# Reordering the attention units group by group, with matching gate fill slots, bias buffers and DMA scratch size

A Trainium2 kernel in Tile, reviewed for correctness before it was run.

## The reference

~~~python
import math
import jax
import jax.numpy as jnp
from jax import lax
import numpy as np
D_MODEL = 1024
BATCH = 1
SEQ = 2048
DEPTH = 1
HEAD_DIM = 64
A_Q_HEADS = 8
A_KV_HEADS = 2
A_WINDOW = 128
B_GROUPS = ((128, 1), (512, 4), (2048, 16))
B_HEADS_PER_GROUP = 8
A_WIDTH = A_Q_HEADS * HEAD_DIM
B_WIDTH = B_HEADS_PER_GROUP * HEAD_DIM
N_BRANCHES = 2
N_BUCKETS = 32
MAX_DISTANCE = 1024
REL_HEADS = A_Q_HEADS + len(B_GROUPS) * B_HEADS_PER_GROUP
PROJ_SIZES = (A_WIDTH, A_KV_HEADS * HEAD_DIM, A_KV_HEADS * HEAD_DIM,
              len(B_GROUPS) * B_WIDTH, len(B_GROUPS) * B_WIDTH, len(B_GROUPS) * B_WIDTH,
              A_WIDTH, B_WIDTH, N_BRANCHES * D_MODEL)
IN_WIDTH = sum(PROJ_SIZES)
EPS = 1e-6
NEG_INF = -1e30
kernel_name = "hybrid_gated_window_dilated_attention_block"
def rms_norm(x, gain):
    xf = x.astype(jnp.float32)
    y = xf * lax.rsqrt(jnp.mean(xf * xf, axis=-1, keepdims=True) + EPS)
    return (y * gain.astype(jnp.float32)).astype(x.dtype)
def t5_bucket(rel):
    half = N_BUCKETS // 2
    max_exact = half // 2
    ret = (rel > 0).astype(jnp.int32) * half
    n = jnp.abs(rel)
    nf = jnp.maximum(n, max_exact).astype(jnp.float32)
    large = max_exact + (jnp.log(nf / max_exact) / math.log(MAX_DISTANCE / max_exact)
                         * (half - max_exact)).astype(jnp.int32)
    large = jnp.minimum(large, half - 1)
    return ret + jnp.where(n < max_exact, n, large)
def banded_attention(q, k, v, half_window, stride, bias_table, sink):
    bsz, L, H, dh = q.shape
    KV = k.shape[2]
    G = H // KV
    blk = half_window
    nb = -(-L // blk)
    Lp = nb * blk
    pad = Lp - L
    qb = jnp.pad(q, ((0, 0), (0, pad), (0, 0), (0, 0))).reshape(bsz, nb, blk, KV, G, dh)
    def windows(t):
        tp = jnp.pad(t, ((0, 0), (blk, blk + pad), (0, 0), (0, 0))).reshape(bsz, nb + 2, blk, KV, dh)
        return jnp.concatenate([tp[:, :-2], tp[:, 1:-1], tp[:, 2:]], axis=2)
    kw = windows(k)
    vw = windows(v)
    scores = jnp.einsum('bnqkgd,bnmkd->bkgnqm', qb, kw).astype(jnp.float32)
    qi = jnp.arange(blk)
    mi = jnp.arange(3 * blk)
    rel = mi[None, :] - blk - qi[:, None]
    bias = bias_table[t5_bucket(rel * stride)]
    bias = bias.transpose(2, 0, 1).reshape(KV, G, 1, blk, 3 * blk).astype(jnp.float32)
    blocks = jnp.arange(nb)[:, None, None] * blk
    qpos = blocks + qi[None, :, None]
    kpos = blocks - blk + mi[None, None, :]
    valid = (kpos >= 0) & (kpos < L) & (jnp.abs(kpos - qpos) <= half_window)
    logits = jnp.where(valid, scores + bias, NEG_INF)
    lse = jax.nn.logsumexp(logits, axis=-1)
    if sink is not None:
        lse = jnp.logaddexp(lse, sink.astype(jnp.float32).reshape(KV, G, 1, 1))
    probs = jnp.exp(logits - lse[..., None])
    out = jnp.einsum('bkgnqm,bnmkd->bnqkgd', probs.astype(v.dtype), vw)
    out = out.reshape(bsz, Lp, H, dh)[:, :L]
    lse = lse.transpose(0, 3, 4, 1, 2).reshape(bsz, Lp, H)[:, :L]
    return out, lse
def dilated_group(q, k, v, window, dilation, bias_table):
    bsz, S, H, dh = q.shape
    L = S // dilation
    def to_sub(t):
        return t.reshape(bsz, L, dilation, H, dh).transpose(0, 2, 1, 3, 4).reshape(bsz * dilation, L, H, dh)
    out, lse = banded_attention(to_sub(q), to_sub(k), to_sub(v), window // (2 * dilation),
                                dilation, bias_table, None)
    out = out.reshape(bsz, dilation, L, H, dh).transpose(0, 2, 1, 3, 4).reshape(bsz, S, H, dh)
    lse = lse.reshape(bsz, dilation, L, H).transpose(0, 2, 1, 3).reshape(bsz, S, H)
    return out, lse
def head_rms_norm(t, gain):
    return rms_norm(t, gain)
def setup_inputs(seed: int = 0) -> dict:
    key = jax.random.key(seed)
    ks = jax.random.split(key, 16)
    f32 = jnp.float32
    x = jax.random.normal(ks[0], (BATCH, SEQ, D_MODEL), f32)
    norm_gain = 1.0 + 0.02 * jax.random.normal(ks[1], (DEPTH, D_MODEL), f32)
    w_in = jax.random.normal(ks[2], (DEPTH, D_MODEL, IN_WIDTH), f32) * D_MODEL ** -0.5
    q_norm_a = 1.0 + 0.02 * jax.random.normal(ks[3], (DEPTH, HEAD_DIM), f32)
    k_norm_a = 1.0 + 0.02 * jax.random.normal(ks[4], (DEPTH, HEAD_DIM), f32)
    q_norm_b = 1.0 + 0.02 * jax.random.normal(ks[5], (DEPTH, HEAD_DIM), f32)
    k_norm_b = 1.0 + 0.02 * jax.random.normal(ks[6], (DEPTH, HEAD_DIM), f32)
    sink_a = 0.5 * jax.random.normal(ks[7], (DEPTH, A_Q_HEADS), f32)
    rel_bias = 0.5 * jax.random.normal(ks[8], (N_BUCKETS, REL_HEADS), f32)
    w_branch_a = jax.random.normal(ks[9], (DEPTH, A_WIDTH, D_MODEL), f32) * A_WIDTH ** -0.5
    w_branch_b = jax.random.normal(ks[10], (DEPTH, B_WIDTH, D_MODEL), f32) * B_WIDTH ** -0.5
    b_merge = 0.1 * jax.random.normal(ks[11], (DEPTH, N_BRANCHES, D_MODEL), f32)
    w_out = jax.random.normal(ks[12], (DEPTH, D_MODEL, D_MODEL), f32) * D_MODEL ** -0.5
    return {"x": x, "norm_gain": norm_gain, "w_in": w_in, "q_norm_a": q_norm_a,
            "k_norm_a": k_norm_a, "q_norm_b": q_norm_b, "k_norm_b": k_norm_b,
            "sink_a": sink_a, "rel_bias": rel_bias, "w_branch_a": w_branch_a,
            "w_branch_b": w_branch_b, "b_merge": b_merge, "w_out": w_out}
def reference(x, norm_gain, w_in, q_norm_a, k_norm_a, q_norm_b, k_norm_b, sink_a,
              rel_bias, w_branch_a, w_branch_b, b_merge, w_out):
    bsz, S, D = x.shape
    n_groups = len(B_GROUPS)
    scale = HEAD_DIM ** -0.5
    split_idx = [int(i) for i in np.cumsum(PROJ_SIZES)[:-1]]
    for layer in range(DEPTH):
        h = rms_norm(x, norm_gain[layer])
        proj = h @ w_in[layer]
        qa, ka, va, qb, kb, vb, ga, gb, mg = jnp.split(proj, split_idx, axis=-1)
        qa = head_rms_norm(qa.reshape(bsz, S, A_Q_HEADS, HEAD_DIM), q_norm_a[layer]) * scale
        ka = head_rms_norm(ka.reshape(bsz, S, A_KV_HEADS, HEAD_DIM), k_norm_a[layer])
        va = va.reshape(bsz, S, A_KV_HEADS, HEAD_DIM)
        ya, _ = banded_attention(qa, ka, va, A_WINDOW, 1, rel_bias[:, :A_Q_HEADS], sink_a[layer])
        ya = ya.reshape(bsz, S, A_WIDTH) * jax.nn.silu(ga)
        qb = head_rms_norm(qb.reshape(bsz, S, n_groups, B_HEADS_PER_GROUP, HEAD_DIM), q_norm_b[layer]) * scale
        kb = head_rms_norm(kb.reshape(bsz, S, n_groups, B_HEADS_PER_GROUP, HEAD_DIM), k_norm_b[layer])
        vb = vb.reshape(bsz, S, n_groups, B_HEADS_PER_GROUP, HEAD_DIM)
        outs = []
        lses = []
        for g, (window, dilation) in enumerate(B_GROUPS):
            c0 = A_Q_HEADS + g * B_HEADS_PER_GROUP
            o, l = dilated_group(qb[:, :, g], kb[:, :, g], vb[:, :, g], window, dilation,
                                 rel_bias[:, c0:c0 + B_HEADS_PER_GROUP])
            outs.append(o)
            lses.append(l)
        alpha = jax.nn.softmax(jnp.stack(lses, axis=0), axis=0)
        yb = jnp.sum(alpha[..., None].astype(x.dtype) * jnp.stack(outs, axis=0), axis=0)
        yb = yb.reshape(bsz, S, B_WIDTH) * jax.nn.silu(gb)
        br_a = ya @ w_branch_a[layer]
        br_b = yb @ w_branch_b[layer]
        gates = jax.nn.sigmoid(mg.reshape(bsz, S, N_BRANCHES, D).astype(jnp.float32)
                               + b_merge[layer].astype(jnp.float32)).astype(x.dtype)
        merged = gates[:, :, 0] * br_a + gates[:, :, 1] * br_b
        x = x + merged @ w_out[layer]
    return x
_drawn_inputs = setup_inputs
def setup_inputs(seed=0):
    import zlib
    import numpy as np
    out = dict(_drawn_inputs(seed))
    spreads = {}
    factors = {'norm_gain': 8.0,
     'q_norm_a': 8.0,
     'k_norm_a': 8.0,
     'q_norm_b': 8.0,
     'k_norm_b': 8.0,
     'sink_a': 8.0,
     'rel_bias': 3.027,
     'b_merge': 8.0}
    for name, (base, spread) in spreads.items():
        noise = np.random.default_rng([zlib.crc32(name.encode()), seed]).standard_normal(out[name].shape)
        drawn = base * np.exp(spread * noise) if base else spread * noise
        out[name] = jnp.asarray(drawn.astype(out[name].dtype))
    for name, factor in factors.items():
        out[name] = (out[name] * factor).astype(out[name].dtype)
    return out
~~~

## The kernel before

This version passed the check below.

Parts that the change does not touch are left out, as marked.

~~~python
from contextlib import ExitStack
import heapq
import numpy as np
import concourse.bass as bass
import concourse.tile as tile
from concourse import mybir
from concourse.masks import make_identity
F32 = mybir.dt.float32
F16 = mybir.dt.float16
I32 = mybir.dt.int32
U16 = mybir.dt.uint16
BF16 = mybir.dt.bfloat16
AF = mybir.ActivationFunctionType
OP = mybir.AluOpType
AX = mybir.AxisListType
PSUM = bass.MemoryType.PSUM
DRAM = bass.MemoryType.DRAM
S = 2048
D = 1024
NT = S // 128
NCH = D // 128
HD = 64
EPS = 1e-6
DIL = (1, 4, 16)
QKE = 2.0 ** -22
PSC = 2.0 ** 14
VSC = 2.0 ** -20
SX = 2.0 ** 10
SE = S + 256
DCS = (3, 1, 5, 0, 4, 2)
BCS = (0, 4, 1, 5, 2, 6, 3, 7)
def unit_order():
    us = [("A", 0, 0)]
    for p in range(4):
        us.append(("B", p, 1))
        if p == 0:
            us.append(("A", 1, 0))
        us.append(("B", p, 2))
        us.append(("B", p, 0))
    return us
UNITS = unit_order()
NU = len(UNITS)
NPAIR = 8 * NU
EVAC = (0.015, 0.025, 0.099)
NORM = (0.028, 0.136, 0.32, 0.626, 0.744, 0.904, 0.962, 1.033, 1.118)
LS = 2.887
LAGS = {'A': (-0.21, 0.002, 0.019, 0.144, 0.276, 0.337, 0.417), 'B': (-0.156, -0.001, 0.042, 0.169, 0.19, 0.379, 0.525)}
LV = {'A': 1.111, 'B': 1.829}
OUT = 0.007
B_LAST = 0.763
DRAIN = 0.8
A_MERGE = (0.085, 0.258, 0.51, 0.671, 1.503, 0.761)
B_MERGE = (-0.037, 0.133, 0.333, 0.507, 0.665, 1.053)
Y_PART = (-0.097, 0.483, 0.709, 0.893, 0.943)
Y_DMA = (-0.097, 0.45, 0.55, 1.05, 1.13, 1.2, 1.25)
Y_MAX_DMA = (0.026, 1.4, 1.45)
GATE = (-0.123, -0.064, 0.329)
W_STEP = (0.4, 0.465, 1.9, 0.445, 4.197, 0.146, 0.342)
W_MAX = (3.762, 3.892)
G_PREP = (5.907, 6.882, 7.102, 7.671, 7.712, 7.812, 7.942)
N_PREP = (6.3, 7.15, 7.753)
B_GAP = (0.4, 0.138, 0.231)
Y_FREE = 0.15
G_LATE = {11: 0.3}
Y_MAX = (0.026, 0.815, 0.839)
Y_MAX_A = (0.026, 1.9, 1.95)
X_LOAD = (15.23, 15.24, 18.98, 18.99, 23.61, 30.1, 23.62, 30.09, 30.58, 30.56, 30.55, 30.57, 33.96, 32.57, 32.55, 34.01)
X_SQ = (18.89, 18.9, 18.99, 19, 24.3, 30.11, 24.51, 30.24, 30.89, 30.62, 30.62, 30.62, 37.13, 44.55, 39.37, 40.39)
X_GROUPS = {(0,): (19.24, 19.72, False), (1,): (19.75, 19.76, False), (2, 3): (19.9, 20.54, False), (4, 5, 6, 7): (30.37, 30.48, False), (8, 9, 10, 11): (30.9, 33.71, False), (12, 13, 14, 15): (44.56, 44.57, False)}
X_PE = {0: (19.73, 'DVE', 19.74, 21.64, 21.65, 19.74, 19.88, 23.62), 1: (19.86, 'DVE', 19.87, 19.88, 21.57, 19.87, 20.18, 23.03), 2: (22.35, 'POOL', 24.76, 25.84, 26.01, 23.48, 25.57, 26.5), 3: (22.91, 'DVE', 23.58, 26.05, 27.83, 24.49, 26.48, 26.92), 4: (30.49, 'DVE', 32.46, 34.41, 34.42, 30.51, 31.01, 32.55), 5: (30.61, 'DVE', 33.39, 33.47, 38.01, 32.03, 32.32, 34.66), 6: (30.49, 'DVE', 34.23, 35.31, 36.43, 37.5, 37.74, 39.35), 7: (30.49, 'DVE', 30.88, 30.89, 31.06, 31.89, 32.12, 35.04), 10: (36.95, 'POOL', 41.96, 45.01, 49.86, 38.74, 45.56, 45.57), 13: (44.58, 'POOL', 50.78, 53.44, 61.29, 48.12, 64.82, 66.98)}
X_DMA = {8: (37.42, 37.43, 43.39, 43.4), 9: (36.06, 36.07, 39.46, 46.11), 11: (34.85, 36.01, 38.39, 38.4), 12: (45.91, 47.44, 48.36, 51.17), 14: (48.63, 56.1, 63.34, 63.35), 15: (46.56, 62.9, 60.99, 62.9)}
X_GN = 18.97
X_G = {0: [(18.9, 19.5), (18.98, 19.51), (18.99, 19.52), 20.36, 21.01, (22.18, 21.66), (24.66, 24.75)], 1: [(22.79, 23.6), (24.47, 23.69), (24.48, 24.31), 24.64, 24.67, (25.93, 25.62), (26.36, 26.13)], 2: [(34.02, 34.03), (37.02, 41.25), (44.25, 45.42), 47.43, 64.83, (67.54, 81.0), (67.55, 81.01)]}
X_W = {'ld': [32.56, 33.99, 33.97, 33.98], 'wg': [37.1, 37.13, 48.78, 36.57], 'ws': [47.23, 63.91, 63.05, 53.79], 'wsum': 66.92, 'wp': 67.32, 'wh': [71.31, 71.02, 67.33, 67.96], 'wl': [74.9, 77.74, 79.0, 70.09]}
X_BANK = {(0, 0): 's', (0, 1): 's', (1, 0): 's', (1, 1): 'pv', (2, 1): 'pv', (3, 0): 's', (3, 1): 'pv', (2, 0): 's', (4, 1): 's', (7, 0): 'pv', (7, 1): 'pv', (5, 1): 's', (4, 0): 's', (5, 0): 'pv', (6, 0): 's', (6, 1): 's', (10, 1): 's', (10, 0): 'pv', (13, 1): 's', (13, 0): 'pv'}
X_MM = ((24.96, 0, 0, (0,)), (26.37, 1, 0, (0,)), (28.74, 0, 0, (1,)), (34.42, 1, 0, (1,)), (40.35, 0, 1, (0, 1)), (40.36, 1, 1, (0, 1)), (53.58, 0, 2, (0, 1)), (63.4, 1, 2, (0, 1)), (73.93, 0, 3, (0, 1)), (74.84, 1, 3, (0, 1)))
X_EV = {(0, 0): (33.0, 34.18), (0, 1): (35.07, 38.26), (1, 0): (45.63, 45.64), (1, 1): (55.06, 62.89), (2, 0): (66.33, 66.34), (2, 1): (65.75, 65.76), (3, 0): (77.45, 77.47), (3, 1): (77.29, 86.83)}
X_WARM = ((6.01, 46), (19.8, 14), (20.47, 25))
X_END = (68.1, 71.1, 75.1)
X_TH = 1.2
T_Y = (2.0, 0.8, 1.6, 1.5, 4.0, 26.0, 0.5, 1.3, 2.1, 1.6, 2.0)
T_P = ((0, 0.0, 0.03), (1, 3.0, 50.0), (2, 56.0, 75.0), (3, 82.0, 102.0), (4, 108.5, 128.3))
T_O = ((0, 62.0, 84.0), (1, 136.4, 154.0), (2, 136.9, 164.6), (3, 183.9, 190.0))
T_G = (143.4, 174.8, 176.0, 177.4)
T_S = (2.0, 11.0, 0.85, 1.6, 0.75, 1.5, 0.9, 1.3, 0.8)
T_H = (157.4, 2.0, 0.02)
T_GATE = (0.1, 0.1, 0.9, 1.0, 1.0)
T_W = (0.3, 5.5, 1.1, 8.5, 0.9, 15.6, 16.1, 17.0, 0.9, 0.8)
T_B = (20.0, 6.5, 1.55, 0.8)
T_BR = (7.0, 0.95, 20.0, 9.0, 34.0)
T_A = (0.3, 0.2, 1.5, 0.8, 1.2)
T_M = (16.0, 14.0, 2.0, 2.0, 1.0)
T_OUT = (0.1, 0.1, 1.431, 2.0)
FILLS = ((2, None, (2, 2, 4, 5)), (3, 0, (8, 9, 10, 12)), (4, 1, (17, 18, 20, 21)), (5, 2, (24, 25, 26, 28)), (6, 3, (32, 35, 37, 38)), (7, 4, (40, 41, 42, 44)), (9, 6, (57, 59, 60, 61)), (10, 7, (64, 65, 66, 68)), (11, 10, (88, 89, 90, 92)), (8, 13, (116, 116, 118, 118)))
XT_BUFS = 14
RING = 576
KQ_COPY = 0.45
V_SLOTS = 12
PT_BUFS = 4
N_BIAS_A = 384
N_BIAS_B = 256
def block_kernel(tc, x, w_units, w_gate, w_mrg, w_brn, w_out, w_bra, gain, qkg, sink, bias_a, bias_b, b_merge, out):
    nc = tc.nc
    V = nc.vector
    A = nc.scalar
    G = nc.gpsimd
    T = nc.tensor
    es = ExitStack()
    cst = es.enter_context(tc.tile_pool(name="cst", bufs=1))
    xs = ExitStack()
    xp = xs.enter_context(tc.tile_pool(name="xp", bufs=1, side="right"))
    wp = es.enter_context(tc.tile_pool(name="wp", bufs=2))
    us = es.enter_context(tc.tile_pool(name="us", bufs=1))
    pj_p = es.enter_context(tc.tile_pool(name="pj", bufs=2, space=PSUM))
    main = ExitStack()
    sm = main.enter_context(tc.tile_pool(name="sm", bufs=2))
    ubuf = us.tile([128, 168], F32, name="ubuf")
    ucount = [0]
    def ucol():
        ucount[0] += 1
        return ubuf[:, ucount[0] - 1:ucount[0]]
    dr = es.enter_context(tc.tile_pool(name="dr", bufs=1, space=DRAM))
    done = set()
    idf = cst.tile([128, 128], F32, name="idf")
    make_identity(nc, idf[:])
    ones = cst.tile([128, 128], F32, name="ones")
    V.memset(ones[:], 1.0)
    XH = xp.tile([128, NCH, SE], F16, name="XH")
    XL = xp.tile([128, NCH, SE], F16, name="XL")
    gn = cst.tile([128, NCH], F32, name="gn")
    def pow2(mx, name):
        m = sm.tile([128, 1], F32, name="pw_m")
        V.tensor_scalar(m[:], mx, 2.0 ** -14, None, OP.max)
        p = sm.tile([128, 1], F32, name="pw_p")
        V.tensor_scalar(p[:].bitcast(I32), m[:].bitcast(I32), 0x7F800000, None, OP.bitwise_and)
        r = sm.tile([128, 1], F32, name="pw_r")
        V.reciprocal(r[:], p[:])
        s = ucol()
        inv = ucol()
        V.tensor_scalar(s[:], r[:], 2.0 ** 14, None, OP.mult)
        V.tensor_scalar(inv[:], p[:], 2.0 ** -14, None, OP.mult)
        return s, inv
    wtiles = {}
    def raw_tile():
        return wp.tile([128, NCH, 384], F32, name="wraw", bufs=1)
# ... lines 146 to 155 left out
    def w_gain(u, i):
        gains(wtiles[u][0], 2 * i, 384 if u < NU else 256)
    held = [False, True]
    def top_halves(v):
        return v.bitcast(BF16).rearrange("p (n k) -> p k n", k=2)[:, 1, :]
    def norm_sum(sq, n=4):
# ... lines 162 to 164 left out
        ps = norm_bank[0]()
        T.matmul(ps[:, 0:n], lhsT=top_halves(ones[:]), rhs=top_halves(sq), start=True, stop=True)
        return ps[:, 0:n]
    def norm_pow(ps):
        held[0] = False
        m = sm.tile([128, 1], F32, name="wm1")
        V.tensor_reduce(m[:], ps, AX.X, OP.add)
        V.tensor_scalar(m[:], m[:], 2.0 ** -28, None, OP.max)
        p = sm.tile([128, 1], F32, name="pw_p")
# ... lines 174 to 180 left out
    def w_square(u, i):
        raw = wtiles[u][0]
        if len(wtiles[u]) == 1:
            wtiles[u] += [wp.tile([128, NCH, 384], F16, name="wh"), wp.tile([128, NCH, 384], F16, name="wl"),
                          sm.tile([128, 4], F32, name="wsq")]
# ... lines 186 to 188 left out
    def w_sum(u):
        ps = norm_sum(wtiles[u][3][:])
        if ps is None:
            return False
        wtiles[u][3] = ps
    def w_pow(u):
# ... lines 195 to 220 left out
    def rs_guess(a, n):
        y = sm.tile([128, 10], F32, name="rs_y", bufs=4)
        V.tensor_scalar(y[:, :n].bitcast(I32), a.bitcast(I32), -0.5, float(0x5F3759DF), OP.mult, OP.add)
        return y[:, :n]
    def rs_newton(a, yv, r, n, pool):
        t = sm.tile([128, 10], F32, name="rs_t", bufs=4)
# ... lines 227 to 246 left out
    zd = [dr.tile([2, S, 132], F32, name=f"zd{p}") for p in range(4)]
    ytd = [dr.tile([128, S], F32, name=f"ytd{c}") for c in range(8)]
    gtd = [dr.tile([128, S], F32, name=f"gtd{c}") for c in range(8)]
    mgd = {k: dr.tile([128, S], F32, name=f"mgd{k}") for k in range(16)}
    ymx = us.tile([128, 32], F32, name="ymx")
    ys, yi = {}, {}
    gp = main.enter_context(tc.tile_pool(name="gp", bufs=1))
    s_p = main.enter_context(tc.tile_pool(name="sp", bufs=3, space=PSUM))
    pt_p = main.enter_context(tc.tile_pool(name="pt", bufs=1, space=PSUM))
    norm_bank = [lambda: pt_p.tile([128, 512], F32, name="pt")]
    pv_p = main.enter_context(tc.tile_pool(name="pv", bufs=2, space=PSUM))
# ... lines 258 to 262 left out
    def tproj_list(ps, wh, wl, c0, q, nch=NCH, XHt=XH, XLt=XL, ch0=0):
# ... lines 264 to 266 left out
        for ch in range(ch0, ch0 + nch):
            for w, xx in ((wh, XHt), (wh, XLt), (wl, XHt)):
                i = len(out)
                out.append(lambda w=w, xx=xx, ch=ch, i=i: T.matmul(
                    ps[:], lhsT=w[:, ch, c0:c0 + 128], rhs=xx[:, ch, ts], start=(i == 0), stop=(i == n - 1)))
        return out
    gw = {}
    def g_load(c, raw=None, parts=(0, 1)):
        if c not in gw:
            if raw is None:
                raw = sp0.tile([128, NCH, 128], F32, name="graw", bufs=2)[:]
# ... lines 278 to 284 left out
    def g_square(c, i=None):
        if len(gw[c]) == 1:
            pool = gp if c > 1 else sp0
            bufs = 1 if c > 1 else 2
            gw[c] += [pool.tile([128, NCH, 128], F16, name="gh", bufs=bufs),
                      pool.tile([128, NCH, 128], F16, name="gl", bufs=bufs),
                      sm.tile([128, 2], F32, name="gsq")]
# ... lines 292 to 295 left out
    def g_sum(c):
        ps = norm_sum(gw[c][3][:, :2 if c < 3 else 1], 2 if c < 3 else 1)
        if ps is None:
            return False
        gw[c][3] = ps
    def g_pow(c):
# ... lines 302 to 317 left out
    def g_step(c, q):
# ... lines 319 to 321 left out
        ps = pj_p.tile([128, 512], F32, name="pj")
        return tproj_list(ps, gh, gl, 0, q), gate_steps(ps, c, q, ih, m)
    def gate_steps(ps, c, q, ih, m):
        th = []
        def tanh():
            th.append(gp.tile([128, 512], F32, name="yo", bufs=3))
# ... lines 328 to 349 left out
    def chain(steps):
        steps = sorted(steps, key=lambda e: e[0])
        done = [0]
        def go(k):
            if done[0] < k or steps[k][1](*steps[k][2:]) is False:
                at(now[0] + .04, go, k)
            else:
# ... lines 357 to 360 left out
    sp0 = st.enter_context(tc.tile_pool(name="sp0", bufs=1))
    qg = sp0.tile([128, 4, HD], F32, name="qg")
    snk = cst.tile([128, 8], F32, name="snk")
    nsnk = cst.tile([128, 8], F32, name="nsnk")
    bmt = cst.tile([128, 16], F32, name="bmt")
    GT, ISIG, NSIG = [], [], []
    bmh = cst.tile([128, 16], F32, name="bmh")
    xts, xss, xps = {}, {}, {}
    def x_load(t):
        xts[t] = sp0.tile([128, D], F32, name="xt", bufs=XT_BUFS)
# ... lines 371 to 379 left out
    def x_square(t):
        g = groups[t]
        if g not in xss:
            xss[g] = [sp0.tile([128, 4], F32, name="xss", bufs=len(X_GROUPS))]
        jk = sp0.tile([128, D], F16, name="jk")
# ... lines 385 to 389 left out
    def x_newton(g, pool):
        ss, y = xss[g]
        xss[g] = sp0.tile([128, 4], F32, name="xr", bufs=len(X_GROUPS))
# ... lines 393 to 404 left out
    def x_hi_rows(t):
        xhs[t] = [sp0.tile([128, D], F16, name="xrow", bufs=4)[:], xts[t][:, :D // 2].bitcast(F16)]
# ... lines 407 to 412 left out
    def x_turn(t, h):
        b = X_BANK[t, h]
        xps[t, h] = ps = (s_p if b == "s" else pv_p).tile([128, 512], F32, name=b)[:].rearrange("p (c t) -> p c t", c=4)
# ... lines 416 to 426 left out
    def head_gain(b):
        g = cst.tile([128, HD], F32, name=f"g{b}")
        V.scalar_tensor_tensor(g[:], qg[:, 2 * b, :], -(HD ** -0.5), qg[:, 2 * b + 1, :], OP.mult, OP.mult)
        m = sm.tile([128, 1], F32, name="gm")
        V.tensor_reduce(m[:], g[:], AX.X, OP.max, apply_absolute_value=True)
        s, i = pow2(m[:], f"g{b}")
        V.tensor_scalar(g[:], g[:], s[:], 2.0 ** -14, OP.mult, OP.mult)
# ... lines 434 to 436 left out
        V.tensor_scalar(nsig[:], s[:], -(2.0 ** 8), None, OP.mult)
        GT.append(g)
        ISIG.append(isig)
        NSIG.append(nsig)
    def warm(n):
        ps = pj_p.tile([128, 512], F32, name="pj")
        v = ones[:].bitcast(F16)
        for _ in range(n):
            T.matmul(ps[:, 0:256], lhsT=v[:, 0:128], rhs=v, start=True, stop=True)
    for t in range(NT):
        at(X_LOAD[t], x_load, t)
# ... lines 448 to 482 left out
    for pos, c, q, halves in X_MM:
        until(pos)
        if (c, q) not in banks:
            banks[c, q] = pj_p.tile([128, 512], F32, name="pj")
# ... lines 487 to 493 left out
            T.matmul(ps[:, o:o + n], lhsT=gw[c][w][:, ch, :], rhs=X[:, ch, 512 * q + o:512 * q + o + n], start=(k == 0), stop=(k == 23))
        if halves[-1] == 1:
            tanh, gate, store = gate_steps(ps, c, q, gw[c][2], None)
            at(X_EV[q, c][0], tanh)
            at(X_EV[q, c][1], gate)
            at(X_EV[q, c][1] + X_TH, store)
    until(1e9)
    st.close()
    wk = main.enter_context(tc.tile_pool(name="wk", bufs=2, reuse_waits="tile"))
    bp = main.enter_context(tc.tile_pool(name="bp", bufs=1, reuse_waits="tile"))
    def xclass(X, g, r):
        return X[:].rearrange("p c (j d) -> p c d j", d=DIL[g])[:, :, r, :]
    class Unit:
        def __init__(self, u):
            self.kind, self.idx, self.g = UNITS[u]
            self.u = u
            assert ("w", u) in done
            self.wh, self.wl = wtiles[u][3:5]
            if self.kind == "A":
                self.nq, self.nk, self.nv = 4, 1, 1
                self.d, self.n = 1, NT
            else:
                self.nq, self.nk, self.nv = 2, 2, 2
                self.d = DIL[self.g]
                self.n = S // self.d // 128
            self.br = 0 if self.kind == "A" else 1
            self.shift = self.kind == "B" and self.n > 1
            self.v, self.kq, self.t, self.done = {}, {}, {}, {}
            self.slot, self.uses = {}, {}
            for i in range(self.n):
                for r in range(self.d):
                    self.uses[r, i] = 2 * (3 - (i in (0, self.n - 1))) if self.kind == "A" else min(self.n, 2)
            if self.kind == "A" or self.g == 0:
                self.nm = us.tile([128, NT, self.nq], F32, name=f"nm{self.kind}", bufs=2)
        def scales(self):
            s, inv = wtiles[self.u][1:3]
            sig = sm.tile([128, 1], F32, name="sig")
            V.tensor_scalar(sig[:], s[:], SX, None, OP.mult)
            self.eps = ucol()
            V.tensor_tensor(self.eps[:], sig[:], sig[:], OP.mult)
            V.tensor_scalar(self.eps[:], self.eps[:], EPS * QKE, None, OP.mult)
            if self.kind == "A":
                self.wsc = ucol()
            else:
                if self.idx not in wb:
                    wb[self.idx] = ubuf[:, ucount[0]:ucount[0] + 3]
                    ucount[0] += 3
                self.wsc = wb[self.idx][:, self.g:self.g + 1]
            V.tensor_scalar(self.wsc[:], inv[:], 2.0 ** 6 / SX, None, OP.mult)
        def bias_load(self):
            big = self.u % 2 == 0
            b = bp.tile([128, 4, N_BIAS_A] if big else [128, 4, 128], F32, name=f"b{self.u % 2}")
            if self.kind == "A":
                self.bias = b
                nc.sync.dma_start(out=b[:], in_=bias_a[self.idx])
            else:
                self.bias = b[:].rearrange("p a b -> p (a b)")[:, :2 * N_BIAS_B].rearrange("p (a b) -> p a b", a=2)
                nc.sync.dma_start(out=self.bias[:], in_=bias_b[self.idx, self.g])
        def bias_scale(self):
            V.tensor_scalar(self.bias[:], self.bias[:], NSIG[self.br][:], None, OP.mult)
    def drain(t):
        return min(t, NPAIR + 1 + DRAIN * (t - NPAIR - 1))
    def subset(X, un, r, c):
        o = (128 * c or S // un.d) - 64 if un.shift else 128 * c
        return xclass((XH, XL)[X], un.g, r)[:, :, o:o + 128]
    ring = wk.tile([128, 6, 2 * RING], F16, name="kq", bufs=1)
    blocks = [0]
    vring = wk.tile([128, V_SLOTS, 2, 130], F16, name="vt", bufs=1)
    vfree = list(range(V_SLOTS))
    G.memset(vring[:, :, :, HD:HD + 1], 2.0 ** -14)
    class Pair:
        def __init__(self, un, subsets):
            self.un, self.subsets = un, subsets
            self.nh = un.nq + un.nk
            self.ps, self.vt = {}, {}
        def matmuls(self, i):
            un, (r, c) = self.un, self.subsets[i]
            self.ps[i] = ps = pj_p.tile([128, 512], F32, name="pj")
            out = []
            h, lo = subset(0, un, r, c), subset(1, un, r, c)
            for ch in range(NCH):
                for lhs, rhs in ((h, un.wh), (h, un.wl), (lo, un.wh)):
                    k = len(out)
                    out.append(lambda lhs=lhs, rhs=rhs, ch=ch, k=k: T.matmul(
                        ps[:, :384], lhsT=lhs[:, ch, :], rhs=rhs[:, ch, :], start=(k == 0), stop=(k == 23)))
            return out
        def plan(self, e):
            for i in range(2):
                for d, f in zip(EVAC, (self.evac_qk, self.v_hi, self.v_lo)):
                    at(e[i] + d, f, i)
            steps = (self.square, self.stats, self.newton, self.scale, self.gain, self.hi, self.lo, self.swap, self.turn)
            for d, f in zip(NORM, steps):
                at(e[1] + d, f)
        def evac_qk(self, i):
            if i == 0:
                self.rw = wk.tile([128, 640], F32, name="rw")
            n = self.nh * HD
            A.activation(self.rw[:, n * i:n * i + n], self.ps[i][:, :n], AF.Copy)
        def v_hi(self, i):
            w = self.nh * HD
            nv = self.un.nv
# ... lines 595 to 605 left out
        def square(self):
            n = 2 * self.nh * HD
            self.sp = wk.tile([128, 2, 6, 2, HD], F16, name="spl")
            self.sq = self.sp[:].rearrange("p a b c d -> p (a b c d)").bitcast(F32)
            A.activation(self.sq[:, :n], self.rw[:, :n], AF.Square)
        def stats(self):
            n = 2 * self.nh
            ss = sm.tile([128, 10], F32, name="qss", bufs=4)
# ... lines 614 to 616 left out
        def newton(self):
            n = 2 * self.nh
            self.rr = sm.tile([128, 10], F32, name="qr", bufs=4)
            rs_newton(*self.ss, self.rr[:, :n], n, True)
        def scale(self):
            n = 2 * self.nh
# ... lines 623 to 650 left out
        def edge(self, r, c, o):
# ... lines 652 to 658 left out
            else:
                first = wk.tile([128, 6, 64], F16, name="kq0", bufs=1)
# ... lines 661 to 664 left out
    class Item:
# ... lines 666 to 694 left out
        def room(self):
            un, W, w = self.un, self.W, self.width
            pr = wk.tile([128, 768], F32, name="pr")
# ... lines 698 to 702 left out
        def logits(self):
# ... lines 704 to 707 left out
            for s, k0, k1 in self.keys:
# ... lines 709 to 711 left out
                else:
                    runs.append([kt, o + k0, o + k1])
            if un.kind == "A":
                self.sv = [s_p.tile([128, 512], F32, name="s")[:, :self.W] for _ in range(2)]
            else:
                t = s_p.tile([128, 512], F32, name="s")
# ... lines 718 to 732 left out
        def maxima(self):
            un, W = self.un, self.W
            if not (un.kind == "A" or un.g == 0):
                self.z = wk.tile([128, 2, 66], F32, name="z", bufs=6)
# ... lines 737 to 745 left out
        def hi(self):
            n = 2 * len(self.segs)
            self.sp = wk.tile([128, 1536], F16, name="p2", bufs=3)[:, :256 * n]
# ... lines 749 to 752 left out
        def turn(self):
            n = 2 * len(self.segs)
            pt = wk.tile([128, 1536], F16, name="pt16", bufs=PT_BUFS)[:, :256 * n]
# ... lines 756 to 758 left out
        def values(self):
            un, n = self.un, len(self.segs)
            self.po = pv_p.tile([128, 2, 72], F32, name="pv")
# ... lines 762 to 767 left out
            for r, c in self.segs:
                un.uses[r, c] -= 1
                if not un.uses[r, c]:
                    vfree.append(un.slot[r, c])
        def z_load(self):
            un, q = self.un, self.i // 2
            assert all(("z", un.idx, g, r, i) in done for g in (1, 2) for r in range(DIL[g]) for i in range(16 // DIL[g]))
            un.t[q] = zz = wk.tile([128, 3, 2, 2, 66], F32, name="zz")
# ... lines 776 to 779 left out
        def out(self, T0):
            un = self.un
            if un.kind == "A":
                q, b = divmod(self.i, 4)
                if q not in un.t:
                    un.t[q] = wk.tile([128, 4, 4, 66], F32, name="zz")
# ... lines 786 to 802 left out
    class YPart:
        def __init__(self, chunk, q, y):
            self.chunk, self.q, self.y = chunk, q, y
        def load(self):
            assert ("gt", self.chunk, self.q) in done
            self.o = gp.tile([128, 512], F32, name="yo", bufs=3)
# ... lines 809 to 820 left out
        def turn(self):
            if held[0]:
                return False
            held[0] = self
            self.ps = pt_p.tile([128, 512], F32, name="pt")
            for b in range(4):
                T.transpose(self.ps[:, 128 * b:128 * b + 128], self.y[:, b, :], idf[:])
        def free(self):
            held[0] = False
        def halves(self):
            self.h = wk.tile([128, 2, 512], U16, name="yh", bufs=1)
# ... lines 832 to 846 left out
        def top(self):
            k = 4 * self.chunk + self.q
            V.tensor_reduce(ymx[:, k:k + 1], self.o[:], AX.X, OP.max, apply_absolute_value=True)
        def store(self):
            nc.sync.dma_start(out=ytd[self.chunk][:, 512 * self.q:512 * self.q + 512], in_=self.o[:])
        def max1(self):
            self.m = sm.tile([128, 1], F32, name="ym")
            V.tensor_reduce(self.m[:], ymx[:, 4 * self.chunk:4 * self.chunk + 4], AX.X, OP.max)
            V.tensor_tensor(self.m[:], self.m[:], self.m[:], OP.mult)
        def max2(self):
            ps = norm_sum(self.m[:], 1)
            if ps is None:
                return False
            self.m = ps
        def max3(self):
            ys[self.chunk], yi[self.chunk] = norm_pow(self.m)
    def a_merge(t, un, za, q):
# ... lines 864 to 866 left out
        n2, e1, e2 = (sm.tile(sh, F32, name=f"am_{k}", bufs=2) for k in "nef")
        sd = sm.tile(sh, F32, name="am_sd", bufs=2)
# ... lines 869 to 880 left out
        def product(c):
            y = wk.tile([128, 4, 2, HD], F32, name="ya")
# ... lines 883 to 889 left out
    def b_merge_q(t, un, zz, q):
# ... lines 891 to 895 left out
        mn, sd = (sm.tile(s1, F32, name=f"bm_{k}", bufs=2) for k in "ns")
        e, ed = (sm.tile([128, 3, 2, 2], F32, name=f"bm_{k}", bufs=2) for k in "ed")
# ... lines 898 to 914 left out
        def sums():
            if q % 2 == 0:
                un.y = wk.tile([128, 4, 128], F32, name="ya")
# ... lines 918 to 924 left out
    psq = us.tile([128, 16], F32, name="psq")
# ... lines 926 to 944 left out
    def mg_step(q, k):
        ps = pj_p.tile([128, 512], F32, name="pj")
# ... lines 947 to 949 left out
    for u in range(NU + 1):
# ... lines 951 to 957 left out
        chain(steps + [(t + d, f, u + 1) for d, f in zip(W_MAX, (w_sum, w_pow))])
    for c, u, slots in FILLS:
        for q, k in enumerate(slots):
            fill.setdefault(k, []).append((g_step, c, q))
        if c == 2:
            continue
# ... lines 964 to 969 left out
    for k in range(8):
        u = 3 + k
        t = 8 * u
        if all(w != u for _, w, _ in FILLS):
            at(t + G_PREP[0] - .01, window, u)
        for j in range(4):
# ... lines 976 to 1025 left out
    sm = es.enter_context(tc.tile_pool(name="sms", bufs=2))
    fin = ExitStack()
    ps_p = fin.enter_context(tc.tile_pool(name="fps", bufs=6, space=PSUM))
    taken = [0]
    def bank():
        taken[0] += 1
        return (pj_p if taken[0] % 8 in (0, 7) else ps_p).tile([128, 512], F32, name="pj" if taken[0] % 8 in (0, 7) else "fps")
    held[1] = False
    norm_bank[0] = bank
    wtp = fin.enter_context(tc.tile_pool(name="wt", bufs=1))
    wt = [wtp.tile([128, 7, 4, 512], F16, name=f"wt{k}") for k in range(2)]
    f1s = ExitStack()
    y0 = f1s.enter_context(tc.tile_pool(name="y0", bufs=1))
    yq = f1s.enter_context(tc.tile_pool(name="yq", bufs=4))
    f1 = ExitStack()
    fg = f1.enter_context(tc.tile_pool(name="f1", bufs=2))
    YS = {}
    (sa, ia), (sb, ib), (so, io) = (scales[k] for k in "abo")
    clock = [0.0]
    def job(us, mm):
        until(clock[0])
        for k, m in enumerate(mm):
            until(clock[0] + us * k / len(mm))
            m()
        clock[0] += us
        return clock[0]
    ygs, ypool = {}, [(fg, 6, "fg")]
    def y_load(c, q):
        ygs[c, q] = ypool[0][0].tile([128, 512], F32, name=ypool[0][2], bufs=ypool[0][1])[:]
# ... lines 1055 to 1070 left out
    for k, (s, inv) in enumerate(((sa, ia), (sb, ib))):
# ... lines 1072 to 1082 left out
        V.tensor_tensor(iv[:], mi[:], inv[:], OP.mult)
        invb.append(iv)
    V.tensor_tensor(bnd[:], invb[0][:], invb[1][:], OP.add)
    V.tensor_scalar(bnd[:], bnd[:], 2.0 ** 31, None, OP.mult)
# ... lines 1087 to 1098 left out
    mtd = [dr.tile([4, 128, 7, 4, 2, 128], F16, name=f"mtd{k}") for k in range(2)]
# ... lines 1100 to 1103 left out
    def b_load(j):
        if j < 3:
            rv = y0.tile([128, 4, 512], F32, name=f"Y0{1 - j % 2}")[:]
# ... lines 1107 to 1128 left out
    def br_tiles(i):
        n = 384 if i < 2 else 256
        bw[i] += [wp.tile([128, NCH, n], F16, name=k) if i < 2 else f2b.tile([128, NCH, n], F16, name=k, bufs=1)
# ... lines 1132 to 1143 left out
    def gate_pair(n, q):
# ... lines 1145 to 1149 left out
        for k in range(2):
            ps = bank()
            g = fg.tile([128, 512], F32, name="fg", bufs=6)
# ... lines 1153 to 1175 left out
    def x_sums(t, c):
        tmp = y0.tile([128, 4, 512], F32, name=f"Y0{c % 2}")
# ... lines 1178 to 1193 left out
    def w_sums(t, n):
        u = NU + 1 + n
        def begin():
# ... lines 1197 to 1199 left out
            t2 = [yq.tile([128, 512], F32, name="yq")[:].bitcast(F16).rearrange("p (b c d) -> p b c d", b=2, c=4) for _ in range(2)]
            b11, b12, b21, b22 = (raw[:, 4 * i:4 * i + 4, 128 * j:128 * j + 128] for i in range(2) for j in range(2))
            o1, o3, o2, o4 = b11, b12, b22, b21
            if n == 0:
                tmp = y0.tile([128, 4, 512], F32, name="Y01")
# ... lines 1205 to 1215 left out
    def gate_group(n):
# ... lines 1217 to 1224 left out
        def tile_():
            return whole(fg.tile([128, 512], F32, name="fg", bufs=6))
# ... lines 1227 to 1232 left out
        def products(ps, x, bl):
            mm = []
            for ch in range(4):
                for k, w in ((0, 0), (1, 0), (0, 1)):
                    i = len(mm)
                    mm.append(lambda ch=ch, k=k, w=w, i=i: T.matmul(
                        ps[:], lhsT=weight(bl, ch)[w], rhs=xblock(x, ch)[k], start=(i == 0), stop=(i == 11)))
            return mm
# ... lines 1241 to 1280 left out
    def y_ahead(c):
        ygs[c, 2] = yq.tile([128, 512], F32, name="yq")[:]
# ... lines 1283 to 1285 left out
    def y_tiles():
        YS[0] = [y0.tile([128, 8, 512], F16, name=f"Y0{k}") for k in range(2)]
# ... lines 1288 to 1300 left out
    f2b = f1s.enter_context(tc.tile_pool(name="f2b", bufs=2))
    rs = ExitStack()
    f2 = rs.enter_context(tc.tile_pool(name="f2", bufs=2, side="right"))
    yp = rs.enter_context(tc.tile_pool(name="yp", bufs=1, side="right"))
    rs2 = ExitStack()
    yp2 = rs2.enter_context(tc.tile_pool(name="yp2", bufs=1, side="right"))
    yp3 = rs2.enter_context(tc.tile_pool(name="yp3", bufs=1, side="right"))
    ypool[0] = yp3, 5, "yg"
    for q, pool in ((1, yp), (2, yp2)):
        YS[q] = [pool.tile([128, 8, 512], F16, name=f"Y{q}{k}") for k in range(2)]
    gates, kept = {}, {}
    def a_blocks(t0, ch, qp):
        a11, a21, a12, a22 = kept[ch, qp], kept[ch, qp + 2], kept[ch + 4, qp], kept[ch + 4, qp + 2]
        t = f2.tile([128, 512], F32, name="ms", bufs=1)[:]
# ... lines 1315 to 1318 left out
        def put(b, v):
            mm = f2.tile([128, 4, 2, 128], F16, name="mm", bufs=4)
# ... lines 1321 to 1338 left out
    def m_load(pool, g, bufs):
        assert all(("m", g // 4, ch, b) in done for ch in range(4) for b in range(7))
        ms[g] = pool.tile([128, 7, 4, 2, 128], F16, name="M", bufs=bufs)
        nc.sync.dma_start(out=ms[g][:], in_=mtd[g // 4][g % 4])
    def gate_load(dc, q):
        for k in range(2):
            gates[dc, q, k] = g = (f2.tile([128, 512], F32, name="kp", bufs=9) if k == 0 else
                                   f2b.tile([128, 512], F32, name="fg1", bufs=3))
# ... lines 1347 to 1373 left out
    for k, (i, q) in enumerate(steps):
# ... lines 1375 to 1385 left out
        if k == 13:
            YS[3] = [y0.tile([128, 8, 512], F16, name=f"Y0{j}") for j in range(2)]
            y_part(clock[0] + T_Y[6], 3, 4, loaded=4)
        if k == 15:
            until(clock[0])
            rs2.close()
            mp_ = rs.enter_context(tc.tile_pool(name="mp", bufs=1, side="right"))
# ... lines 1393 to 1396 left out
    f3 = fin.enter_context(tc.tile_pool(name="f3", bufs=2))
    xr = {}
    def x_load2(g):
        for i in range(2):
            for h in range(2):
                xr[g, i, h] = f3.tile([128, 512], F32, name=f"xr{i}{h}")
                nc.sync.dma_start(out=xr[g, i, h][:], in_=x[128 * g + 1024 * i:128 * g + 1024 * i + 128,
                                                            512 * h:512 * h + 512])
    def product_list(ps, a, b, m, cols=slice(0, 512)):
        mm = []
        for ch in range(4):
            for k, w in ((0, 0), (0, 1), (1, 0)):
                i = len(mm)
                mm.append(lambda ch=ch, k=k, w=w, i=i: T.matmul(
                    ps[:, :cols.stop - cols.start], lhsT=m[:, a, ch, k, :], rhs=wt[w][:, b, ch, cols], start=(i == 0), stop=(i == 11)))
        return mm
    def group(g):
        assert all(("b", j, b) in done for j in range(4) for b in range(7))
        x11, x12, x21, x22 = (xr[g, i, h] for i in range(2) for h in range(2))
        p1, u2 = (wp.tile([128, 512], F32, name=k) for k in ("wh", "wl"))
        p5, u3 = (f3.tile([128, 512], F32, name=f"pr{i}", bufs=1) for i in range(2))
# ... lines 1418 to 1454 left out
    order.close()
    rs.close()
    fin.close()
    es.close()
def _t5_bucket(rel):
    half, exact = 16, 8
    n = np.abs(rel)
    nf = np.maximum(n, exact).astype(np.float64)
    large = exact + (np.log(nf / exact) / np.log(1024 / exact) * (half - exact)).astype(np.int64)
    large = np.minimum(large, half - 1)
    return (rel > 0).astype(np.int64) * half + np.where(n < exact, n, large)
def _bias_index(width, half, stride):
    q = np.arange(128)[:, None]
    rel = np.arange(width)[None, :] - (width - 128) // 2 - q
    return np.where(np.abs(rel) <= half, _t5_bucket(rel * stride), 32)
def _unit_cols(kind, j, g):
    if kind == "A":
        return np.concatenate([np.arange(256 * j, 256 * j + 256), np.arange(512 + 64 * j, 576 + 64 * j),
                               np.arange(640 + 64 * j, 704 + 64 * j)])
    o = 512 * g + 128 * j
    return np.concatenate([np.arange(b + o, b + o + 128) for b in (768, 2304, 3840)])
def _rows(w):
    return w.reshape(-1, 128, w.shape[1]).transpose(1, 0, 2)
def _layout(x, norm_gain, w_in, q_norm_a, k_norm_a, q_norm_b, k_norm_b, sink_a, rel_bias,
            w_branch_a, w_branch_b, b_merge, w_out):
    w = w_in[0]
    w_units = np.stack([_rows(w[:, _unit_cols(*u)]) for u in UNITS])
    cols = [5376 + 128 * c for c in range(8)] + [6400 + 128 * c + 1024 * k for c in (6, 7) for k in range(2)]
    w_gate = np.stack([_rows(w[:, c:c + 128]) for c in cols])
    wb = np.concatenate([w_branch_a[0], w_branch_b[0]], axis=0)
    w_mrg = np.stack([
        _rows(np.concatenate([w[:, 6400 + 128 * c:6528 + 128 * c], w[:, 7424 + 128 * c:7552 + 128 * c]], axis=1))
        for c in DCS[:6]])
    w_brn = np.stack([_rows(np.concatenate([wb[:, 128 * c:128 * c + 128] for c in BCS[i:i + 3] or BCS[:1]], axis=1))
                      for i in (0, 3, 5)])
    w_bra = wb.reshape(4, 128, 2048)
    wo = np.stack([_rows(w_out[0][:, 512 * h:512 * h + 512]) for h in range(2)])
    tab = np.concatenate([rel_bias, np.full((1, rel_bias.shape[1]), -1e30, np.float32)], axis=0)
    ba = tab[_bias_index(N_BIAS_A, 128, 1)][:, :, :8]
    bias_a = ba.transpose(2, 0, 1).reshape(2, 4, 128, N_BIAS_A).transpose(0, 2, 1, 3)
    bias_b = np.stack([tab[_bias_index(N_BIAS_B, 64, DIL[g])][:, :, 8 + 8 * g:16 + 8 * g]
                       .transpose(2, 0, 1).reshape(4, 2, 128, N_BIAS_B).transpose(0, 2, 1, 3)
                       for g in range(3)], axis=1)
    qkg = np.stack([q_norm_a[0], k_norm_a[0], q_norm_b[0], k_norm_b[0]])[None]
    bm = b_merge[0].reshape(2, 8, 128).transpose(2, 0, 1).reshape(128, 16)
    return [x[0], w_units, w_gate, w_mrg, w_brn, wo, w_bra, norm_gain.reshape(NCH, 128).T, qkg, sink_a, bias_a, bias_b, bm]
_INS = ["x", "w_units", "w_gate", "w_mrg", "w_brn", "w_out", "w_bra", "gain", "qkg", "sink", "bias_a", "bias_b", "b_merge"]
def kernel(**inputs):
    import concourse.bacc as _bacc
    from concourse.bass_utils import run_bass_kernel_spmd as _run
    nc = _bacc.Bacc("TRN2", target_bir_lowering=False, num_devices=1)
    arrays, args = {}, []
    for name, a in zip(_INS, _layout(**{k: np.asarray(v) for k, v in inputs.items()})):
        a = np.ascontiguousarray(a)
        arrays[f"in_{name}_dram"] = a
        args.append(nc.dram_tensor(f"in_{name}_dram", a.shape, mybir.dt.from_np(a.dtype), kind="ExternalInput").ap())
    args.append(nc.dram_tensor("out_0_dram", (S, D), F32, kind="ExternalOutput").ap())
    with tile.TileContext(nc, schedule_with_timeline_sim=True) as tc:
        block_kernel(tc, *args)
    r = _run(nc, [arrays], core_ids=[0])
    return r.results[0]["out_0_dram"].reshape(1, S, D)
~~~

## The change

The change runs both windowed-attention units first, then the dilated units one group at a time: all four head pairs at dilation 16, then at dilation 4, then at dilation 1, where the three groups are merged. Partial results that the merge reads back from DRAM are then written several units before they are needed. The gate projections used as filler matmuls move to slots that suit the new order. Both bias buffers become large enough for a windowed unit, and a smaller dynamic DMA scratch pays for the extra SBUF.

~~~diff
--- before.py
+++ after.py
@@ -29,16 +29,9 @@
 SE = S + 256
 DCS = (3, 1, 5, 0, 4, 2)
 BCS = (0, 4, 1, 5, 2, 6, 3, 7)
 def unit_order():
-    us = [("A", 0, 0)]
-    for p in range(4):
-        us.append(("B", p, 1))
-        if p == 0:
-            us.append(("A", 1, 0))
-        us.append(("B", p, 2))
-        us.append(("B", p, 0))
-    return us
+    return [("A", 0, 0), ("A", 1, 0)] + [("B", p, g) for g in (2, 1, 0) for p in range(4)]
 UNITS = unit_order()
 NU = len(UNITS)
 NPAIR = 8 * NU
 EVAC = (0.015, 0.025, 0.099)
@@ -90,9 +83,9 @@
 T_BR = (7.0, 0.95, 20.0, 9.0, 34.0)
 T_A = (0.3, 0.2, 1.5, 0.8, 1.2)
 T_M = (16.0, 14.0, 2.0, 2.0, 1.0)
 T_OUT = (0.1, 0.1, 1.431, 2.0)
-FILLS = ((2, None, (2, 2, 4, 5)), (3, 0, (8, 9, 10, 12)), (4, 1, (17, 18, 20, 21)), (5, 2, (24, 25, 26, 28)), (6, 3, (32, 35, 37, 38)), (7, 4, (40, 41, 42, 44)), (9, 6, (57, 59, 60, 61)), (10, 7, (64, 65, 66, 68)), (11, 10, (88, 89, 90, 92)), (8, 13, (116, 116, 118, 118)))
+FILLS = ((2, None, (2, 2, 4, 5)), (3, 0, (8, 9, 10, 12)), (4, 1, (17, 19, 21, 23)), (5, 3, (33, 35, 37, 39)), (6, 5, (49, 51, 53, 55)), (7, 7, (65, 67, 69, 71)), (9, 9, (81, 82, 84, 86)), (10, 10, (88, 90, 92, 94)), (11, 11, (97, 99, 101, 103)), (8, 13, (116, 116, 118, 118)))
 XT_BUFS = 14
 RING = 576
 KQ_COPY = 0.45
 V_SLOTS = 12
@@ -540,9 +533,9 @@
                     ucount[0] += 3
                 self.wsc = wb[self.idx][:, self.g:self.g + 1]
             V.tensor_scalar(self.wsc[:], inv[:], 2.0 ** 6 / SX, None, OP.mult)
         def bias_load(self):
-            big = self.u % 2 == 0
+            big = True
             b = bp.tile([128, 4, N_BIAS_A] if big else [128, 4, 128], F32, name=f"b{self.u % 2}")
             if self.kind == "A":
                 self.bias = b
                 nc.sync.dma_start(out=b[:], in_=bias_a[self.idx])
@@ -1501,9 +1494,9 @@
 _INS = ["x", "w_units", "w_gate", "w_mrg", "w_brn", "w_out", "w_bra", "gain", "qkg", "sink", "bias_a", "bias_b", "b_merge"]
 def kernel(**inputs):
     import concourse.bacc as _bacc
     from concourse.bass_utils import run_bass_kernel_spmd as _run
-    nc = _bacc.Bacc("TRN2", target_bir_lowering=False, num_devices=1)
+    nc = _bacc.Bacc("TRN2", target_bir_lowering=False, num_devices=1, dynamic_dma_scratch_size=1024)
     arrays, args = {}, []
     for name, a in zip(_INS, _layout(**{k: np.asarray(v) for k, v in inputs.items()})):
         a = np.ascontiguousarray(a)
         arrays[f"in_{name}_dram"] = a
~~~

## The check

The check is the build for the chip, then a run in the instruction-level simulator with its race detector on. The run must end, and the outputs must be finite and agree with the reference within bounds. The ways it can end:

A. it passes
B. a data race: two accesses to the same memory (SBUF, PSUM or DRAM) that nothing orders, a PSUM bank conflict among them
C. a semaphore race: a wait that different increments can meet, or an increment or clear that is not ordered with a wait and can change what the wait sees
D. deadlock or hang: instructions wait on each other for ever, whether the build finds the cycle, the simulator stops, or the run times out
E. NaN or inf turns up in an output or on the way
F. wrong values: finite, but they differ from the reference by more than the check allows
G. a read of memory that was never written or still holds another tile's data, or an access out of bounds
H. the build refuses the kernel: no space, an operand or instruction that the hardware rules do not allow, or a check of the builder such as low-precision accumulation
I. the chip stops the program with an error

## The review, before the run

`UNITS` is now A0, A1, then B(p,2) as units 2–5, B(p,1) as 6–9 and B(p,0) as 10–13. `NU` stays 14 and `NPAIR` stays 112. `_layout` builds `w_units` from the same list, so weights follow the order. `bias_a` and `bias_b` are indexed by `idx` and `g`, not by unit number.

**Bias buffers.** A1 moves to odd unit 1, where the old `b1` of [128,4,128] could not hold [128,4,384]. `big = True` fixes that. A B unit still slices the first 512 columns of either tile. A load for unit u waits for release of unit u−2's tile, as before.

**Space.** `b1` grows from 2048 to 6144 bytes per partition, 4 KiB more. If the default scratch is the 16 KiB that the Trainium skill's page "SBUF — State Buffer" subtracts, 1024 bytes returns 15 KiB. That scratch serves descriptors for DMAs issued from GpSimd. Every DMA shown is on `nc.sync`; one on `G` in the omitted lines would be the risk.

**Merge inputs.** `z_load` asserts every ("z", idx, 1/2, r, i). Units 2–9 all precede unit 10. `zd{p}` has separate DRAM storage for each p, so partial results held longer do not overwrite each other. `wb[idx]` reserves three columns once and fills all three before the merge, in a different order. The `ubuf` count is unchanged.

**Gate order.** `YPart.load` asserts ("gt", chunk, q).
- Chunk 2 is projected in slots 2, 2, 4, 5 and chunk 3 in 8, 9, 10, 12. A1 starts at slot 8. Its first quarter needs block 4 from slot 10, then normalisation, logits, values and merge, so its load falls around slot 16. The last gate quarter is out by about 13.5 and is needed near 22.
- Chunks 4–7 finish by slot 71, before unit 10 starts at slot 80.

**Gate weight buffers.** `gh` and `gl` have one buffer for c > 1. Once the weights are loaded, their preparation starts near 8u+6.88. The tight pairs are c=9, last slot 86, against 86.88, and c=10, last slot 94, against 94.88. The old table had the same margin (38 against 38.88). First slots all lie at or after 8(u+1).

**Windows.** Units 3–10 without a gate were 5, 8, 9 and are now 4, 6, 8. Each still gets its `window` call, so the raw weight tile has an allocator for all eight pieces.

**Value slots.** `vfree` holds 12. A→A at the boundary needs no more than A's interior. B0→B0 keeps the old block 0 until the last item while new blocks arrive. The old B0→B1 boundary did the same. B2 blocks have one use and free sooner.

**Rotating tiles.** `nmB` has two buffers. Unit 12 reuses unit 10's buffer after 96, while unit 10's merge should end in the low 90s. `nmA` has two tiles for two units. `zz`, `ya`, `yo` and the `pt` bank see the same rate as inside one unit. A busy `held[0]` returns False and is retried.

**Least trust.** `kq0` has `bufs=1`, and B0 units are now back to back, while they used to be three units apart. Unit 11's copy near slot 90 must wait for unit 10's last logits, which come at about the same time. Those logits depend on unit 10's blocks and earlier score banks, not on unit 11's `kq0`. The scheduler can therefore place them first, and no cycle is visible.

The hand-managed `ring` of 1152 columns is the second concern. New transitions B2→B1, B1→B0 and B0→B0 depend on omitted offset code. Sixteen blocks per unit leave a continuous counter unchanged, and the old order already mixed all four layouts.

**Numerics.** Arithmetic per unit is unchanged.

Chances: A 0.67, B 0.03, C 0.01, D 0.10, E 0.01, F 0.06, G 0.03, H 0.08, I 0.01.

Forecast: A

## The result

The version deadlocked.

~~~text
DeadlockException: Deadlock detected!
Tile kq0_16885 (needed by I-16886, InstActivation from kernel.py::654) is waiting for a slot of tag 'kq0' (without tag= or offset=, a tile's tag is its name) of pool 'wk' (bufs=1); all of that tag's slots are held by kq0_15511.
Tile pj_16980 (needed by I-16981, InstMatmult from kernel.py::263) is waiting for a slot of tag 'pj' (without tag= or offset=, a tile's tag is its name) of pool 'pj' (bufs=2); all of that tag's slots are held by pj_16851, pj_16920.
If the tiles on a line above must be live at the same time, raise bufs= for their tag or give some of them another tag.
  line 1505, in kernel: with tile.TileContext(nc, schedule_with_timeline_sim=True) as tc:
~~~

## Why

**Where the two waiters stand.** Up to that point the change shortens the file by seven lines, so the tool's line 654 is line 661 of the earlier listing. That is the line right after `first = wk.tile([128, 6, 64], F16, name="kq0", bufs=1)` in `edge`. Line 263 is likewise earlier line 270, the `T.matmul` in `tproj_list`.

If the numbers rise with code order, as they seem to, that order is: kq0_15511, pj_16851, kq0_16885 with its activation I-16886, pj_16920, pj_16980 with its matmul I-16981.

**What `kq0` holds.** In `subset`, a shifted unit's block c starts at `128 * c - 64`. Block 0 uses `S // un.d` instead, so it starts at the last 64 positions. By this geometry `first` would keep those 64 columns until the last item of the sequence. At dilation 1 there is one sequence of 16 blocks, so the tile would live for the whole unit and on into the next unit's pipeline.

**What the order changed.** The dilation-1 units used to be units 4, 7, 10 and 13. They are now 10, 11, 12 and 13, so a new block 0 comes to its copy while the previous unit's tail is still in flight. With one slot, that copy waits for the previous tile's last reader.

**What the message implies.** Take the first instruction in code order that could not be placed. All it depends on comes earlier, so only a slot can stop it. If the message lists every slot waiter, that instruction is I-16886. All earlier readers of kq0_15511 were then already placed, so at least one reader comes after I-16886 in the code. Two `kq0` tiles are live at once there.

**The likely cycle.**
1. I-16886, on ScalarE, waits for kq0_15511.
2. pj_16851 and pj_16920 wait for readers behind it on ScalarE, such as `A.activation(self.rw[:, n * i:n * i + n], self.ps[i][:, :n], AF.Copy)`.
3. Both `pj` buffers stay taken, so I-16981 cannot start on TensorE.
4. The score matmuls that read kq0_15511 come later on TensorE, so the slot is never released.

Steps 2 and 4 need the two engines to keep code order there, or data dependences to the same effect. `order.close()` near the end hints at an ordering context, but its opening is not printed.

**Repair, not run.** No repair is shown. The smallest is `bufs=2` on `kq0`, at 6 × 64 × 2 = 768 bytes per partition. It lets the new block be copied while the old one is still to be read, so it would remove the cause named here and not merely quiet the build. Moving the copy behind the previous unit's last scores, or keeping dilation-1 units apart, would serve the same end. More `pj` buffers are no ready way out: the pools `pj`, `s`, `pt` and `pv` as printed already take 2 + 3 + 1 + 2 = 8 PSUM banks, two `kq0` tiles would still be live at once, and nothing shows that TensorE would then reach the last reader.

**Lines with no part in it.** `big = True` and `dynamic_dma_scratch_size=1024` concern space, and neither tag in the message depends on them. The new `FILLS` slots may decide that a filler was the matmul caught. A block projection also takes a `pj` tile.

**Not settled.** The evidence does not show:
- which unit each tile number belongs to;
- whether dilation-4 units also take `kq0`, since the branch condition is not printed (the old order passed with a dilation-4 unit after a dilation-1 unit three times; dilation-4 units side by side, and one directly before a dilation-1 unit, are new);
- which reader of kq0_15511 is the last;
- whether 768 more bytes fit;
- whether anything else fails after this stop.

## On a chip

The build stops here, so no program reaches a chip. The conflict is more than a checker's objection, because the code wants two `kq0` values alive in one slot: in the likely cycle the engines would wait for ever, and without the wait the copy would overwrite columns still to be read. This rests on the code and the build message.

## The review in hindsight

The review named the right tile as its least trusted place and still forecast A, with D at 0.10. The step that failed was: "Those logits depend on unit 10's blocks and earlier score banks, not on unit 11's `kq0`. The scheduler can therefore place them first, and no cycle is visible."

It followed data dependences and the score banks. It did not ask what stands in front of those logits on TensorE, or what a stalled copy holds up. The printed code had part of the answer. `pj` has `bufs=2` and serves block projections and gate fillers alike, and `evac_qk` copies the q and k columns of a projection out of it with `A.activation`. Had the copy been supposed on ScalarE, the chain copy, evacuation, projection, logits would have closed wherever the engines keep code order. The copy's engine itself is not printed.

It also wrote that copy and logits come "at about the same time" and did not settle which comes first in the code. With one buffer, that is the first question. Left open, it called for a far larger share on D.

Its checks of the bias buffers, merge inputs and gate slots are not contradicted by this result, but the build stopped before the simulator could test them.

## What to carry to other kernels

When a change reorders units of work, list every single-buffered tile that lives across a whole unit and check the new neighbours: does the next unit write that tag before the previous unit's last read, in code order? If so, two tiles are live at once in code order; where the last read can be held up behind that write, give the tag a second buffer or move the write later. Do not rely on the scheduler to move the reader forward. Follow what the waiting instruction can hold up, above all the evacuation of a small PSUM pool that the reader's engine must get through first.
